# Hybrid attention and state-space layer with modulated norms and gated feed-forward

A Trainium2 kernel in Tile, and a series of changes to it. Each change is traced through the code, then its result is given.

The kernel works through 2048 tokens in four blocks of 512: per block it normalises and modulates the input, projects queries, keys, values, gates and convolved state-space inputs, and parks them in DRAM tiles. The projections and the feed-forward split their operands into high and low F32R halves, three TensorE matmuls per product; the PSUM banks carry tags such as `d` and `st`. Attention and the chunked state-space scan are Python generators in `sides`; `tick` advances the first of them between the yields of the main projection, so their instructions are interleaved as the code is traced. The feed-forward then combines sums and differences of quadrants of its operands before the down projection and the final norm. Tile derives the waits between engines from tile accesses, and tagged pools with fixed `bufs` decide when a new tile may be written.

## The inputs

The reference program's inputs, by name, type and shape:

~~~text
x: float32 [1, 2048, 1024]
c: float32 [1, 1024]
positions: int32 [1, 2048]
w_ada: float32 [1, 1024, 6144]
b_ada: float32 [1, 6144]
norm1_w: float32 [1, 1024]
w_in: float32 [1, 1024, 2312]
conv_w: float32 [1, 4, 1024]
conv_b: float32 [1, 1024]
dt_bias: float32 [1, 8]
a_log: float32 [1, 8]
d_skip: float32 [1, 8]
attn_sinks: float32 [1, 8]
ssm_norm_w: float32 [1, 512]
w_out: float32 [1, 1024, 1024]
norm2_w: float32 [1, 1024]
w_gate_up: float32 [1, 1024, 5632]
w_down: float32 [1, 2816, 1024]
final_norm_w: float32 [1024]
~~~

## The kernel

This version passes the check below. Parts that the changes do not touch are left out, as marked.

~~~python
import math
from contextlib import ExitStack, nullcontext
from itertools import chain
import numpy as np
import concourse.bass as bass
import concourse.tile as tile
from concourse import mybir
from concourse.masks import make_identity
from concourse._compat import with_exitstack
F32 = mybir.dt.float32
F32R = mybir.dt.float32r
I32 = mybir.dt.int32
AF = mybir.ActivationFunctionType
ALU = mybir.AluOpType
P = 128
S = 2048
D = 1024
KT = D // P
T = 512
NB = S // T
NT = T // P
FF = 2816
NF = FF // P
KP = NF // 2
CHUNKS = ((0, 4), (4, 8), (8, 11))
EPS = 1e-6
NEG = -1e30
RAW, SPLIT = 5, 6
TMP, M1, M2, M4 = 8, 3, 8, 4
MIX, MIX2, MIX1, RATIO_UP = 0.78, 1.1, 1.5, 0.75
URGENT = 1000
HALF = 32
ROPE_THETA = 10000.0
TWO_PI_1 = 6.25
TWO_PI_2 = float((np.float32(2 * math.pi - 6.25).view(np.int32) & np.int32(-4096)).view(np.float32))
TWO_PI_3 = float(np.float32(2 * math.pi - TWO_PI_1 - TWO_PI_2))
PI_IN = float(np.nextafter(np.float32(math.pi), np.float32(0)))
ROUND = 1.5 * 2.0 ** 23
@with_exitstack
def hymba_layer(ctx, tc, xT, xtok, pos, wada, wadk, vecs, rows, wq, wkv, wz, wx, wo, wgu, wd, outT):
    nc = tc.nc
    cst = ctx.enter_context(tc.tile_pool(name="cst", bufs=1))
    wt = ctx.enter_context(tc.tile_pool(name="wt", bufs=1))
    fw = ctx.enter_context(tc.tile_pool(name="fw", bufs=1))
    mixing, projecting, widening = ExitStack(), ExitStack(), ExitStack()
    sb = mixing.enter_context(tc.tile_pool(name="mix", bufs=1, side="right"))
    xp = widening.enter_context(tc.tile_pool(name="mxp", bufs=1))
    ip = projecting.enter_context(tc.tile_pool(name="inp", bufs=1, side="right"))
    pp = ctx.enter_context(tc.tile_pool(name="pp", bufs=1, space=bass.MemoryType.PSUM))
    dr = ctx.enter_context(tc.tile_pool(name="dr", bufs=1, space=bass.MemoryType.DRAM))
    def big(tag, bufs, dt=F32, pool=sb):
        return pool.tile([P, T], dt, name=tag, tag=tag, bufs=bufs)
    def pair(tag, bufs, dt=F32R, pool=sb):
        two = pool.tile([P, 2, T], dt, name=tag, tag=tag, bufs=bufs)
        return two[:, 0, :], two[:, 1, :]
    def bank(tag, bufs):
        return pp.tile([P, T], F32, name=tag, tag=tag, bufs=bufs)
    def dense():
        return bank("d", 4)
    def side_bank(i):
        return bank(("am", "at", "sm", "st")[i], 1)
    def tmp():
        return big("t", TMP, pool=fw)
    def sums(pool=fw):
        return big("acc", 1, pool=pool)
    class tiles:
        def __init__(self, pool, n1, n2, n4):
            self.pool, self.n1, self.n2, self.n4 = pool, n1, n2, n4
        def m1(self):
            return small([P, 2 * P], "m1", self.n1, pool=self.pool)
        def m2(self):
            return big("m2", self.n2, pool=self.pool)
        def m4(self):
            return self.pool.tile([P, 2, T], F32R, name="m4", tag="m4", bufs=self.n4)
    common, extra = tiles(sb, M1, M2, M4), tiles(xp, 3, 9, 4)
    def norm_bank():
        return dense()
    def small(shape, name, bufs=2, dt=F32, pool=sb):
        return pool.tile(shape, dt, name=name, tag=name, bufs=bufs)
    def const(shape, name, dt=F32, pool=sb):
        return pool.tile(shape, dt, name=name, tag=name, bufs=1)
# ... lines 82 to 89 left out
    dt_bias, a_log, d_skip, sinks = (row[:, i * 8:(i + 1) * 8] for i in range(4))
    ident = const([P, P], "ident", pool=cst)
    make_identity(nc, ident)
    ones = const([P, P], "ones", pool=cst)
    nc.gpsimd.memset(ones, 1.0)
    invf = const([P, HALF], "invf", pool=ip)
    freqs = np.float32(ROPE_THETA) ** (-np.arange(HALF, dtype=np.float32) / np.float32(HALF))
    for j in range(HALF):
        nc.gpsimd.memset(invf[:, j:j + 1], float(freqs[j]))
    upper = const([P, P], "upper")
    nc.gpsimd.affine_select(out=upper, in_=ones, pattern=[[1, P]], compare_op=ALU.is_ge, fill=0.0,
                            base=0, channel_multiplier=-1)
    later_f = big("s", 3, pool=fw)[:, 0:P]
    nc.gpsimd.affine_select(out=later_f, in_=ones, pattern=[[-1, P]], compare_op=ALU.is_ge, fill=0.0,
                            base=-1, channel_multiplier=1)
    later_r = const([P, P], "later_r", F32R)
    nc.vector.tensor_copy(later_r, later_f)
    later = later_r.bitcast(F32)
    amask = const([P, 3 * P], "amask")
    nc.gpsimd.memset(amask, 0.0)
    for before in (amask[:, 0:P], amask[:, 2 * P:3 * P]):
        nc.gpsimd.affine_select(out=before, in_=before, pattern=[[1, P]], compare_op=ALU.is_ge, fill=NEG, base=-1,
# ... lines 112 to 134 left out
    def ada_loads(batch, ws):
        for w, src in zip(ws, wadk[batch]):
            nc.sync.dma_start(w.rearrange("p h t -> p (h t)"), src)
        return ws
    def ada_products(ws, out, ks):
        for k in ks:
            nc.tensor.matmul(out[0:1, :], ccol[:, k:k + 1], ws[k // 2][:, k % 2, :], start=k == 0, stop=k == KT - 1)
    def ada_columns(out, turned, d):
        line = tmp()[0:1, :]
        nc.scalar.copy(line, out[0:1, :])
# ... lines 145 to 151 left out
    def urgent():
        return tc.high_priority(URGENT)
    def behind(engine):
        traced = nc.cur_bb.bb.instructions
        return tc.issue_after(next(i for i in reversed(traced) if i.engine == engine and i.name not in held_back))
# ... lines 157 to 178 left out
        def work():
            return common.m2()[:, 0:n]
# ... lines 181 to 196 left out
    def rope_tables(angles):
        for dst, r in angles:
            nc.scalar.activation(dst, r, AF.Sin)
    def rsqrt(y, ms, n, eng=nc.vector, tag="rsq", pool=cst):
        scr = small([P, 3, n], tag, 1, pool=pool)
        a, b, xh = (scr[:, i, :] for i in range(3))
        nc.vector.tensor_scalar(a.bitcast(I32), ms.bitcast(I32), 1, None, ALU.logical_shift_right)
        nc.vector.tensor_scalar(y.bitcast(I32), a.bitcast(I32), -1.0, float(0x5F3759DF), ALU.mult, ALU.add)
        if eng is nc.gpsimd:
            eng.tensor_scalar(xh, ms, -0.5, 0.0, ALU.mult, ALU.add)
            for _ in range(3):
                eng.tensor_tensor(a, y, y, ALU.mult)
                eng.tensor_tensor(b, a, xh, ALU.mult)
                eng.tensor_scalar(a, b, 1.0, 1.5, ALU.mult, ALU.add)
                eng.tensor_tensor(y, a, y, ALU.mult)
            return
        for _ in range(3):
            nc.vector.tensor_tensor(a, y, y, ALU.mult)
            nc.vector.scalar_tensor_tensor(b, a, -0.5, ms, ALU.mult, ALU.mult)
            nc.vector.scalar_tensor_tensor(y, b, 1.5, y, ALU.add, ALU.mult)
    split_d = {}
    def weight(src, n, key, store, fresh=False):
        two = wt.tile([P, 2, 528], F32R, name="w", tag="w", bufs=SPLIT)
# ... lines 220 to 223 left out
        raw = wt.tile([P, 528], F32, name="raw", tag="raw", bufs=RAW)
# ... lines 225 to 227 left out
        if store:
            split_d[key] = dr.tile([P, 2, n], F32, name="w_" + "_".join(str(k) for k in key))
            nc.sync.dma_start(split_d[key], two[:, :, :n].bitcast(F32))
        return hi, lo
    def mm3(out, ahi, alo, bhi, blo, first, last):
        nc.tensor.matmul(out, ahi, bhi, start=first, stop=False)
        nc.tensor.matmul(out, ahi, blo, start=False, stop=False)
        mm3.last = nc.tensor.matmul(out, alo, bhi, start=False, stop=last)
    def square_into(acc, x, first, eng=nc.gpsimd, tmp=tmp):
        if first:
            nc.scalar.activation(acc, x, AF.Square)
        else:
            sq = tmp()[:, 0:x.shape[1]]
            nc.scalar.activation(sq, x, AF.Square)
            eng.tensor_tensor(acc, acc, sq, ALU.add)
    def rstd(acc, eng=nc.vector, st=None):
        st, n = norm_bank() if st is None else st, acc.shape[1] // P
        for t in range(n):
            nc.tensor.matmul(st[:, 2 * t:2 * t + 2], acc[:, t * P:(t + 1) * P], ones[:, 0:2], start=True, stop=True)
        return root_of(st, n, eng)
    def root_of(st, n, eng=nc.vector):
        ms = small([P, NT], "ms", 1, pool=cst)[:, 0:n]
        return root_of_sum(ms, n, eng, st[:, 0:2 * n].rearrange("p (t k) -> p t k", k=2)[:, :, 0])
    def root_of_sum(ms, n, eng=nc.vector, total=None):
        nc.vector.tensor_scalar(ms, ms if total is None else total, 1.0 / D, EPS, ALU.mult, ALU.add)
        y = small([P, NT], "rstd", 5, pool=cst)[:, 0:n]
# ... lines 254 to 272 left out
    def spread(y, bc=None, dg=None):
# ... lines 274 to 276 left out
        return bc
    def modulated(x, bc, scale, shift, into):
        nc.vector.scalar_tensor_tensor(x, x, scale, bc, ALU.mult, ALU.mult)
        hi, lo = into
# ... lines 281 to 287 left out
    def halved(two):
        return two[:, 0, :], two[:, 1, :]
    taken = [0]
    def operand():
        group = taken[0] // 4 % 3
        taken[0] += 1
        return pair(f"hl{group}", 4, pool=xp if group == 2 else ip)
# ... lines 295 to 315 left out
    q_d = [dr.tile([P, T], F32, name=f"q{t}") for t in range(S // P)]
    z_d = [dr.tile([P, T], F32, name=f"z{t}") for t in range(S // P)]
    kv_d = [dr.tile([P, 2 * P], F32, name=f"kv{t}") for t in range(S // P)]
    xs_d = [dr.tile([8, P, T], F32, name=f"xs{b}") for b in range(NB)]
    dt_of = {}
    def staged():
        return small([P, 256], "so", 6, pool=ip)
    def rope(dst, src, heads, gt, eng=nc.gpsimd):
        s4 = src.rearrange("p (h two j) -> p h two j", two=2, j=HALF)
        d4 = dst.rearrange("p (h two j) -> p h two j", two=2, j=HALF)
# ... lines 326 to 349 left out
    def queries(b, h):
        yield from two_parts(b, h, "q", wq, lambda part, t, ps: query(b, part, t, ps))
    def query(b, part, t, ps):
        q = staged()
        rope(q, ps, 4, b * NT + t)
        nc.sync.dma_start(q_d[b * NT + t][:, part * 256:part * 256 + 256], q)
    def two_parts(b, h, name, src, done):
        store, banks = b == (0 if name == "z" else 1), [None, None]
        for kh in range(2):
            for part in range(2):
                if kh == 0:
                    banks[part] = [dense(), dense()]
                outs = [banks[part][t // 2][:, t % 2 * 256:t % 2 * 256 + 256] for t in range(NT)]
                for kp in (2 * kh, 2 * kh + 1):
                    whi, wlo = weight(src[part][kp], 512, (f"{name}{part}", kp), store)
                    for e in range(2):
                        k, cs = 2 * kp + e, slice(e * 256, (e + 1) * 256)
                        for t, out in enumerate(outs):
                            ts = slice(t * P, (t + 1) * P)
                            mm3(out, h[k][0][:, ts], h[k][1][:, ts], whi[:, cs], wlo[:, cs],
                                k == 0 and t % 2 == 0, k == KT - 1 and t % 2 == 1)
                    if kp % 2 == 0:
                        yield
                if kh:
                    with urgent():
                        for t, out in enumerate(outs):
                            done(part, t, out)
                yield
    def first_columns(h):
# ... lines 379 to 394 left out
        for t, ps in enumerate(qb):
            q = extra.m2()
            rope(q, ps, 8, t, nc.vector)
            nc.sync.dma_start(q_d[t], q)
    def key_value(b, t, ps, eng=nc.gpsimd):
        kv = staged()
        rope(kv[:, 0:P], ps[:, 0:P], 2, b * NT + t, eng)
        nc.scalar.copy(kv[:, P:2 * P], ps[:, P:2 * P])
        nc.vector.tensor_tensor(dt_of[b][:, t, :], ps[:, 2 * P:2 * P + 8], dt_bias, ALU.add)
        nc.sync.dma_start(kv_d[b * NT + t], kv)
    def keys_values(b, h, halves=(0, 1), bank_of=lambda i: dense()):
        if b and 0 in halves:
            dt_of[b] = small([P, NT, 8], "dt", 3)
        for half in halves:
            for t, ps in (yield from tokens(b, h, "kv", wkv, 264, (2 * half, 2 * half + 1), bank_of)):
                with urgent():
                    key_value(b, t, ps)
            yield
    def convolved(b, h):
        ending = []
        def end(c, cv, o):
            with behind(mybir.EngineType.Activation):
                nc.scalar.activation(o, cv, AF.Tanh)
            with behind(mybir.EngineType.DVE):
                nc.vector.scalar_tensor_tensor(o, o, 1.0, cv, ALU.add, ALU.mult)
            nc.sync.dma_start(xs_d[b][c], o)
        def evicted(c, ps):
            cin = small([P, T + 3], "cin", 2, pool=ip)
            nc.gpsimd.tensor_copy(cin[:, 0:3], halo[:, c, :])
            nc.scalar.copy(cin[:, 3:T + 3], ps)
            nc.gpsimd.tensor_copy(halo[:, c, :], cin[:, T:T + 3])
            cv, o = big("s", 3, pool=fw), big("sx", 2, pool=ip)
            nc.scalar.activation(cv, cin[:, 0:T], AF.Identity, scale=conv_w[:, c, 0:1], bias=conv_b[:, c:c + 1])
            nc.vector.scalar_tensor_tensor(cv, ps, conv_w[:, c, 3:4], cv, ALU.mult, ALU.add)
            nc.scalar.activation(o, cin[:, 1:1 + T], AF.Copy, scale=conv_w[:, c, 1:2])
            nc.vector.scalar_tensor_tensor(o, cin[:, 2:2 + T], conv_w[:, c, 2:3], o, ALU.mult, ALU.add)
            nc.gpsimd.tensor_tensor(cv, cv, o, ALU.add)
            return c, cv, o
        for c in range(8):
            ps = dense()
            for half in range(2):
                if half:
                    if ending:
                        end(*ending.pop())
                    yield
                whi, wlo = weight(wx[c, half], T, ("x", c, half), b == 1)
                for i in range(4):
                    k = 4 * half + i
                    ws = slice(i * P, (i + 1) * P)
                    mm3(ps, whi[:, ws], wlo[:, ws], h[k][0], h[k][1], k == 0, k == KT - 1)
            with urgent():
                ending.append(evicted(c, ps))
            if c == 7:
                end(*ending.pop())
            yield
    def gated(b, h):
        def gate(part, t, ps):
            z, th = staged(), big("s", 3, pool=fw)[:, 0:256]
            nc.scalar.activation(th, ps, AF.Tanh, scale=0.5)
            nc.vector.scalar_tensor_tensor(z, th, 1.0, ps, ALU.add, ALU.mult)
            nc.sync.dma_start(z_d[b * NT + t][:, part * 256:part * 256 + 256], z)
        yield from two_parts(b, h, "z", wz, gate)
    spill = [dr.tile([8, P, T], F32, name=f"mix{b}") for b in range(NB)]
    mid = [dr.tile([8, P, T], F32, name=f"mid{b}") for b in range(NB)]
    carry = {"state": None}
    neg_a = const([P, 8], "neg_a")
    k_ring = const([P, 2, 2, P], "k_ring", F32R)
    v_ring = const([P, 2, P], "v_ring")
    def steps(b):
        x32 = dt_of[b].rearrange("p t h -> p (t h)")
# ... lines 465 to 493 left out
    def bc64(v):
        return v.unsqueeze(2).broadcast_to([P, 8, 64])
    def by_head(x):
        return x.rearrange("p (h d) -> p h d", d=64)
    def attentions(b, m):
        late = []
        def values_of(sms, slots, t):
            got = {}
            def turn(half):
                pT = m.m4().bitcast(F32).rearrange("p h t -> p (h t)").rearrange("p (b j k) -> p b j k", b=4, j=2)
                for j in range(2):
                    transposed(sms[2 * half + j], pT, len(slots), j)
                yield
                if half == 0:
                    got["out"] = m.m2()
                values(got["out"], pT, slots, half)
                if half:
                    nc.sync.dma_start(spill[b][0:4, :, t * P:(t + 1) * P].rearrange("c p t -> p c t"),
                                      got["out"].rearrange("p (c t) -> p c t", c=4))
                yield
            return turn
        def load(t):
            q, kv = m.m2(), m.m1()
            nc.sync.dma_start(kv, kv_d[b * NT + t])
            nc.sync.dma_start(q, q_d[b * NT + t])
            return q, kv
        held, nxt = None, load(0)
        yield
        for t in range(NT):
            gt, (q, kv) = b * NT + t, nxt
            slot = gt % 2
            slots = [0] if gt == 0 else [0, 1]
            mask = amask[:, P:2 * P] if gt == 0 else amask[:, (1 - slot) * P:(3 - slot) * P]
            ps = bank("am", 1)
            nc.tensor.transpose(ps[:, 0:P], kv[:, 0:P], ident)
            nc.scalar.copy(k_ring[:, 0, slot, :], ps[:, 0:P])
            nc.vector.tensor_tensor(k_ring[:, 1, slot, :], ps[:, 0:P], k_ring[:, 0, slot, :].bitcast(F32), ALU.subtract)
            ps = bank("at", 1)
            for j in range(4):
                nc.tensor.transpose(ps[:, j * P:(j + 1) * P], q[:, j * P:(j + 1) * P], ident)
            qT = m.m4()
            qhi, qlo = qT[:, 0, :], qT[:, 1, :]
            nc.scalar.activation(qhi, ps, AF.Copy, scale=0.125)
            nc.vector.scalar_tensor_tensor(qlo, ps, 0.125, qhi.bitcast(F32), ALU.mult, ALU.subtract)
            st = small([P, 4, 8], "ast", 1)
            yield
            sms = []
            for pair_of in range(2):
                sms.extend(scores(m, st, qhi, qlo, slots, mask, pair_of))
                probabilities(st, sms, slots, pair_of)
                if pair_of and t + 1 < NT:
                    nxt = load(t + 1)
                yield
                if held:
                    yield from held(pair_of)
            load_values(kv, slot)
            held = values_of(sms, slots, t)
        for half in range(2):
            yield from held(half)
    def load_values(kv, slot):
        nc.gpsimd.tensor_copy(v_ring[:, slot, :], kv[:, P:2 * P])
    def scores(m, st, qhi, qlo, slots, mask, pair_of):
# ... lines 556 to 607 left out
    def ssds(b, stepping, m):
        def load(t):
            xl = m.m4().bitcast(F32).rearrange("p h t -> p (h t)").rearrange("p (c t) -> p c t", c=8)
            z, ts = m.m2(), slice(t * P, (t + 1) * P)
            nc.sync.dma_start(xl, xs_d[b][:, :, ts].rearrange("c p t -> p c t"))
            nc.sync.dma_start(z, z_d[b * NT + t])
            return [xl[:, c, :] for c in range(8)], z
# ... lines 615 to 619 left out
        def factors(t, g):
            hs, u = slice(4 * g, 4 * g + 4), m.m4()
            uhi, ulo = u[:, 0, :], u[:, 1, :]
            nc.vector.tensor_tensor(uhi.rearrange("p (h l) -> p h l", h=4), ub,
                                    ahi[:, t, hs].bitcast(F32).unsqueeze(2).broadcast_to([P, 4, P]), ALU.mult)
            nc.gpsimd.tensor_tensor(ulo.rearrange("p (h l) -> p h l", h=4), ub,
                                    alo[:, t, hs].unsqueeze(2).broadcast_to([P, 4, P]), ALU.mult)
            return uhi, ulo
        def decays(u, cbt):
            sg = bank("sm", 1)
            nc.tensor.matmul(sg, later_r, u[0], start=True, stop=False)
            nc.tensor.matmul(sg, later_r, u[1], start=False, stop=True)
            dm = m.m2()
            nc.scalar.activation(dm, sg, AF.Exp)
            d3 = dm.rearrange("p (h l) -> p h l", h=4)
            nc.vector.tensor_tensor(d3, d3, cbt.unsqueeze(1).broadcast_to([P, 4, P]), ALU.mult)
            return dm
        def normed(y, rs):
            for g in range(2):
                gs = slice(g * 256, (g + 1) * 256)
                nc.scalar.activation(y[:, gs], y[:, gs], AF.Copy, scale=rs[:, g:g + 1])
        def turned(y, o, ts):
            ps = bank("st", 1)
            for c in range(4):
                nc.tensor.transpose(ps[:, c * P:(c + 1) * P], y[:, c * P:(c + 1) * P], ident)
            o3 = o.rearrange("p (c t) -> p c t", c=4)
            for c in range(4):
                nc.scalar.activation(o3[:, c, :], ps[:, c * P:(c + 1) * P], AF.Copy, scale=snw[:, c:c + 1])
            nc.sync.dma_start(dst[4:8, :, ts].rearrange("c p t -> p c t"), o3)
        for t in range(NT):
            ts = slice(t * P, (t + 1) * P)
            x, z = nxt
            ecs, edte, etot = (ex[:, i, t, :] for i in range(3))
            u = factors(t, 0)
            ps = bank("st", 1)
            for c in range(4):
                nc.tensor.transpose(ps[:, c * P:(c + 1) * P], x[c], ident)
            xdt, xsd, xdte = m.m2(), m.m2(), m.m2()
            nc.vector.tensor_tensor(by_head(xdt), by_head(ps), bc64(dt[:, t, :]), ALU.mult)
            nc.vector.tensor_tensor(by_head(xsd), by_head(ps), bc64(d_skip), ALU.mult)
            nc.gpsimd.tensor_tensor(by_head(xdte), by_head(xdt), bc64(edte), ALU.mult)
            ps = bank("sm", 1)
            for g in range(2):
                nc.tensor.matmul(ps[:, g * P:(g + 1) * P], x[4 + g], x[6 + g], start=True, stop=True)
            cbt = m.m1().rearrange("p (g l) -> p g l", g=2)
            nc.vector.tensor_tensor(cbt, ps[:, 0:2 * P].rearrange("p (g l) -> p g l", g=2),
                                    upper.unsqueeze(1).broadcast_to([P, 2, P]), ALU.mult)
            yield
            ps = bank("st", 1)
            for g in range(2):
                nc.tensor.transpose(ps[:, g * P:(g + 1) * P], x[4 + g], ident)
            btok = m.m1()
            nc.scalar.copy(btok, ps[:, 0:2 * P])
            ms = [decays(u, cbt[:, 0, :])]
            u = factors(t, 1)
            yield
            if out:
                normed(out[0], out[3])
            old = carry["state"]
            if old is not None:
                y = m.m2()
                yo = bank("st", 1)
                for g in range(2):
                    nc.tensor.matmul(yo[:, g * 256:(g + 1) * 256], x[6 + g], old[:, g * 256:(g + 1) * 256],
                                     start=True, stop=True)
                nc.vector.tensor_tensor(by_head(y), by_head(yo), bc64(ecs), ALU.mult)
                nc.gpsimd.tensor_tensor(y, y, xsd, ALU.add)
            else:
                y = xsd
            yield
            if out:
                turned(*out[:3])
            ms.append(decays(u, cbt[:, 1, :]))
            if t + 1 < NT:
                nxt = load(t + 1)
            yield
            st = bank("st", 1)
            for g in range(2):
                nc.tensor.matmul(st[:, g * 256:(g + 1) * 256], btok[:, g * P:(g + 1) * P],
                                 xdte[:, g * 256:(g + 1) * 256], start=True, stop=True)
            new = big("state", 2)
            if old is not None:
                nc.gpsimd.tensor_tensor(by_head(new), by_head(old), bc64(etot), ALU.mult)
                nc.vector.tensor_tensor(new, new, st, ALU.add)
            else:
# ... lines 705 to 713 left out
            ss = small([P, 2], "ss", 1)
            o = m.m2()
            for g in range(2):
                nc.scalar.activation(o[:, g * 256:(g + 1) * 256], y[:, g * 256:(g + 1) * 256], AF.Square,
                                     accum_out=ss[:, g:g + 1])
            nc.vector.tensor_scalar(ss, ss, 1.0 / 256, EPS, ALU.mult, ALU.add)
            rs = small([P, 2], "rs", 2)
            rsqrt(rs, ss, 2, nc.vector if t == NT - 1 else nc.gpsimd, "rss", sb)
            out = (y, o, ts, rs)
            yield
        for _ in range(2):
            yield
        normed(out[0], out[3])
        for _ in range(2):
            yield
        turned(*out[:3])
        yield
    def mixed(b, mix, cs, into):
        got = []
        for c in cs:
            hi, lo = into(c)
            nc.sync.dma_start(lo.bitcast(F32), spill[b][c])
            got.append((hi, lo))
        def split():
            for n, (hi, lo) in enumerate(got):
                nc.scalar.activation(hi, lo.bitcast(F32), AF.Copy)
                nc.vector.tensor_tensor(lo, lo.bitcast(F32), hi.bitcast(F32), ALU.subtract)
                mix.append((hi, lo))
                if n % 2:
                    yield
        return split()
    def out_proj(b, y_of, mix, bank_of, acc, norm=None, each=lambda c: None):
        nxt = load_x(b, 0) if b < 2 else None
        for c in range(KT):
# ... lines 748 to 765 left out
        def root():
            y_of[b] = rstd(acc, st=norm and norm())
# ... lines 768 to 774 left out
    act_d = [{n: dr.tile([KP, P, T], F32, name=f"act{s}_{n}") for n in ("b11", "b21", "b22", "t1", "t2", "t3", "t4")}
             for s in range(2)]
    held = {}
    def halves(x, eng):
        two = wt.tile([P, 2, 528], F32R, name="w", tag="w", bufs=SPLIT)
        hi, lo = two[:, 0, 0:T], two[:, 1, 0:T]
        nc.scalar.activation(hi, x, AF.Copy)
        eng.tensor_tensor(lo, x, hi.bitcast(F32), ALU.subtract)
        return hi, lo
    def load_w(src):
        raw = wt.tile([P, 528], F32, name="raw", tag="raw", bufs=RAW)[:, 0:T]
        nc.sync.dma_start(raw, src)
        return raw
    def operand_tiles(ops, pool, names, bufs=None):
        for n in names:
            ops[n] = [pair("b", bufs or 4 * len(names), pool=pool) for _ in range(4)]
    def fetched_mid(s, k, which):
# ... lines 792 to 795 left out
        return h
    def scaled(s, k, bc, which, h=None):
        h = h or fetched_mid(s, k, which)
        for i, j in which:
# ... lines 800 to 802 left out
    def shifted(into, x, sh):
        hi, lo = into
        nc.scalar.activation(hi, x, AF.Identity, bias=sh)
        nc.vector.scalar_tensor_tensor(lo, x, sh, hi.bitcast(F32), ALU.add, ALU.subtract)
    def kept(into, x, eng=nc.gpsimd):
        hi, lo = into
        nc.scalar.activation(hi, x, AF.Copy)
        eng.tensor_tensor(lo, x, hi.bitcast(F32), ALU.subtract)
    def shift_of(k, i):
        return sh2[:, k + 4 * i:k + 4 * i + 1]
    def operands_first(s, ops, bc, halves=(0, 1)):
        which = [(i, 0) for i in halves]
        x = fetched_mid(s, 0, which)
# ... lines 816 to 826 left out
    scaled_d = [[[dr.tile([P, T], F32, name=f"scaled{s}{i}{k}") for k in range(4)] for i in range(2)] for s in range(2)]
    scaled_01 = [dr.tile([P, T], F32, name=f"scaled01{k}") for k in range(4)]
    def fetched_scaled(src, x=None):
        x = tmp() if x is None else x
        nc.sync.dma_start(x, src)
        return x
    def operands_between(s, ops, bc):
        def load(k):
            return fetched_mid(s, k, ((0, 1),)), fetched_scaled(scaled_d[s][0][k])
        nxt = load(0)
# ... lines 837 to 845 left out
    raw_d = [[dr.tile([P, T], F32, name=f"raw_{n}{k}") for n in ("b22", "t3", "t2", "t4")] for k in range(4)]
    def sums_ahead(s, bc):
        def load(k):
            h = fetched_mid(s, k, ((1, 1),))
            for at, src in (((0, 1), scaled_01[k]), ((0, 0), scaled_d[s][0][k]), ((1, 0), scaled_d[s][1][k])):
                h[at] = fetched_scaled(src)
            return h
# ... lines 853 to 864 left out
        for k in range(4):
            got = summed(k, held.pop(0))
            if k < 3:
                for to, x in zip(raw_d[k], got):
                    nc.sync.dma_start(to, x)
            else:
                sums_ahead.last = dict(zip(("b22", "t3", "t2", "t4"), got))
            yield
            if k < 2:
                held.append(load(k + 2))
                yield
    def operands_kept(ops):
        for n, src in zip(("t2", "t3", "b22", "t4"), (2, 1, 0, 3)):
            got = []
            for k in range(3):
                x = tmp()
                scaled.last = nc.sync.dma_start(x, raw_d[k][src])
                got.append(x)
            for k, x in enumerate((*got, sums_ahead.last[n])):
                if n == "b22":
                    shifted(ops[n][k], x, shift_of(k, 1))
                else:
                    kept(ops[n][k], x, nc.gpsimd if n == "t4" else nc.vector)
    def operands_last(s, ops, bc):
        for k in range(4):
            h = {}
            for i in range(2):
                h[i, 0] = tmp()
                nc.sync.dma_start(h[i, 0], scaled_d[s][i][k])
            h.update(scaled(s, k, bc, ((1, 1), (0, 1))))
            shifted(ops["b22"][k], h[1, 1], shift_of(k, 1))
            t3, t1, t2, t4 = h[1, 1], h[0, 1], h[0, 0], h[1, 0]
            nc.vector.scalar_tensor_tensor(t3, h[1, 1], dsh[:, k:k + 1], h[0, 1], ALU.add, ALU.subtract)
            kept(ops["t3"][k], t3, nc.vector)
            nc.vector.tensor_tensor(t1, h[0, 1], h[0, 0], ALU.subtract)
            kept(ops["t1"][k], t1)
            yield
            nc.vector.scalar_tensor_tensor(t2, h[0, 0], shift_of(k, 0), t3, ALU.add, ALU.add)
            kept(ops["t2"][k], t2, nc.vector)
            nc.vector.scalar_tensor_tensor(t4, h[1, 0], shift_of(k, 1), t2, ALU.add, ALU.subtract)
            kept(ops["t4"][k], t4)
            yield
    def product(out, a, b, first, ks=range(4)):
        for k in ks:
            ks = slice(k * P, (k + 1) * P)
            ahi, alo = a[0][:, ks], a[1][:, ks]
            bhi, blo = b[k]
            nc.tensor.matmul(out, ahi, bhi, start=first and k == 0, stop=False, skip_group_check=True)
            nc.tensor.matmul(out, ahi, blo, start=False, stop=False, skip_group_check=True)
            mm3.last = nc.tensor.matmul(out, alo, bhi, start=False, stop=k == 3, skip_group_check=True)
    def quad(s, f, ops, banks, fresh, behind):
        with tc.issue_after(scaled.last.ins) if behind else nullcontext():
            a11, a21, a22, a12 = (load_w(wgu[f, u, half]) for u, half in ((0, 0), (1, 0), (1, 1), (0, 1)))
        w11 = halves(a11, nc.vector)
        w12 = halves(a12, nc.vector)
        s1, s2, s3, s4 = (big("s", 3, pool=fw) for _ in range(4))
        nc.vector.tensor_tensor(s1, a21, a22, ALU.add)
        nc.vector.tensor_tensor(s2, s1, a11, ALU.subtract)
        ws1 = halves(s1, nc.vector)
        ws2 = halves(s2, nc.vector)
        other = nc.gpsimd if s else nc.vector
        other.tensor_tensor(s3, a11, a21, ALU.subtract)
        ws3 = halves(s3, nc.vector)
        other.tensor_tensor(s4, a12, s2, ALU.subtract)
        ws4 = halves(s4, nc.vector)
        w22 = halves(a22, nc.vector)
        pa, pb, pc, pd = banks
        u2, u3, c22 = tmp(), tmp(), tmp()
        product(pa, w11, ops["b11"], True)
        nc.scalar.activation(u2, pa, AF.Copy)
        yield
        product(pa, w12, ops["b21"], False)
        g1, g2 = tmp(), tmp()
        nc.scalar.activation(g1, pa, AF.Tanh, scale=0.5)
        nc.vector.scalar_tensor_tensor(g1, g1, 1.0, pa, ALU.add, ALU.mult)
        yield
        product(pc, ws1, ops["t1"], True)
        nc.scalar.activation(c22, pc, AF.Copy)
        yield
        turns = ((pb, ws2, "t2", True), (pd, ws3, "t3", True), (pc, ws4, "b22", False), (pa, w22, "t4", True))
        if fresh:
            for k in range(4):
                for out, w, name, new in turns:
                    product(out, w, ops[name], new, (k,))
                if k < 3:
                    yield
# ... lines 951 to 954 left out
        def keep(name, x):
            nc.sync.dma_start(act_d[s][name][f // 2], x)
# ... lines 957 to 990 left out
    sum_d = {n: dr.tile([4, P, KP * P], F32, name=f"wd_{n}") for n in ("s1", "s2", "s3", "s4")}
    first_d = dr.tile([4, P, T], F32, name="first_d")
# ... lines 993 to 1018 left out
    def steps_of(act, src, banks, new, done):
        for c, (lo, hi) in ((c + e, chunk) for c in (0, 2) for chunk in CHUNKS for e in range(2)):
# ... lines 1021 to 1023 left out
            raw = wt.tile([P, 528], F32, name="raw", tag="raw", bufs=RAW)[:, 0:n]
            nc.sync.dma_start(raw, src(c)[:, lo * P:hi * P])
            two = wt.tile([P, 2, 528], F32R, name="w", tag="w", bufs=SPLIT)
# ... lines 1027 to 1037 left out
    class pairs:
        def __init__(self, s):
            self.s, self.x, self.u2, self.u3, self.banks, self.acc = s, {}, {}, {}, {}, {}
            self.pool = None
# ... lines 1042 to 1049 left out
            def of(c):
                return sum_d[src][c] if isinstance(src, str) else wd[c + 4 * src[0], src[1]]
            def gate(i, c):
                return gate2[:, c + 4 * i:c + 4 * i + 1]
            def added(i, j, c, y):
                x = self.x[i, j, c]
                nc.vector.scalar_tensor_tensor(x, y, gate(i, c), x, ALU.mult, ALU.add)
            def spilled(i, j, c):
                nc.sync.dma_start(mid[2 * s + j][c + 4 * i], self.x.pop((i, j, c)))
# ... lines 1059 to 1109 left out
        def tiles(self, j):
            return [self.x[i, j, c] for i in range(2) for c in range(4)]
        def last(self, act, of, gate):
# ... lines 1113 to 1119 left out
            def ready(c):
                for lo, hi in CHUNKS:
                    n = (hi - lo) * P
                    raw = wt.tile([P, 528], F32, name="raw", tag="raw", bufs=RAW)[:, 0:n]
# ... lines 1124 to 1127 left out
                    kept_w[c, lo] = w0, w1
            def summed(part, x, first, end):
                for t in range(m):
                    nc.tensor.matmul(accs[part][:, 2 * t:2 * t + 2], x[:, t * P:(t + 1) * P], ones[:, 0:2],
# ... lines 1132 to 1169 left out
            drain(ends[1])
    def final(b, x2, ts, acc, last=False):
        pool = final.pool
        y = rstd(acc[:, ts], st=side_bank(2)) if b < NB - 1 else quick_root(acc, ts.stop // P - ts.start // P, pool)
# ... lines 1174 to 1188 left out
    def drain(side):
        for _ in side:
            pass
    def opening():
# ... lines 1193 to 1209 left out
        def fetched(kp):
            raws = [wt.tile([P, 528], F32, name="raw", tag="raw", bufs=RAW)[:, 0:n] for n in (T, T, 528)]
# ... lines 1212 to 1219 left out
        def reduced(i, w):
            nc.vector.tensor_tensor_reduce(w, w, csil, 0.5, b_ada[:, i:i + 1], ALU.mult, ALU.add, mod[:, i:i + 1])
        def scale_of(d):
            nc.vector.scalar_tensor_tensor(scl1[:, d:d + 1], mod[:, 8 + d:9 + d], 1.0, n1w[:, d:d + 1],
                                           ALU.add, ALU.mult)
# ... lines 1225 to 1228 left out
        def pair_ready(kp, raws):
            ds, ws, xs = (2 * kp, 2 * kp + 1), [], []
            for raw in raws:
                two = wt.tile([P, 2, 528], F32R, name="w", tag="w", bufs=SPLIT)
# ... lines 1233 to 1252 left out
        for _ in range(4):
            taken[0] += 1
            spare.append(ip.tile([P, 2, T], F32R, name="hl0", tag="hl0", bufs=4).bitcast(F32))
# ... lines 1256 to 1303 left out
    y_of, sides, due, pending, ada_rest = {}, [], [0.0], [], []
    def tick(ratio):
        for entry in list(pending):
            entry[0] -= 1
            if entry[0] == 0:
                pending.remove(entry)
                entry[1]()
        if ada_rest:
            next(ada_rest[0], None)
        due[0] += ratio
        while due[0] >= 1.0:
            due[0] -= 1.0
            with urgent():
                while sides and next(sides[0], sides) is sides:
                    sides.pop(0)
    def beside(main, ratio):
        for i, _ in enumerate(main):
            yield i
            tick(ratio(i) if callable(ratio) else ratio)
    def run(main, ratio):
        drain(beside(main, ratio))
    def finish(last):
        while last in sides:
            if next(sides[0], sides) is sides:
                sides.pop(0)
# ... lines 1329 to 1342 left out
    def norm_ahead(b, at):
# ... lines 1344 to 1347 left out
        return h
    def take(g, n):
        for _ in range(n):
            next(g)
    with tc.manual_schedule(engines={mybir.EngineType.PE}):
# ... lines 1353 to 1377 left out
        ada_rest.append(rest)
        run(queries(2, h), MIX2)
        run(keys_values(2, h), MIX2)
        prepared(2)
        nxt = norm_ahead(3, (8, 13, 22, 34, 37))
        run(convolved(2, h), MIX2)
        finish(mix0)
        mix = []
        g = gated(2, h)
        take(g, 4)
        for _ in range(4):
            tick(MIX2)
        split = mixed(0, mix, range(KT), lambda c: operand())
        for _ in beside(g, MIX1):
            next(split, None)
        drain(split)
        run(out_proj(0, y_of, mix, lambda c: dense(), sums()), MIX1)
        h = nxt
        run(queries(3, h), MIX1)
        run(keys_values(3, h), MIX1)
        mix, conv, begun = [], convolved(3, h), 0
        while mix1 in sides:
            take(conv, 1)
            tick(1.0)
            begun += 1
        sides.append(attentions(2, common))
        widening.close()
        early = ctx.enter_context(ExitStack())
        bp = early.enter_context(tc.tile_pool(name="b0", bufs=1, reuse_waits="tile"))
        split = mixed(1, mix, range(KT), lambda c: pair("b", 12, pool=bp))
        ops = {}
        operand_tiles(ops, bp, ("b11",), 12)
        for i in range(6):
            if i >= begun - 2:
                take(conv, 1)
            tick(0.5)
            if i > 1:
                next(split, None)
            if i == 1:
                dg = diagonal(y_of[0])
            if i == 3:
# ... lines 1419 to 1440 left out
        drain(rest)
    sides.extend([attentions(3, common), ssds(2, stepping[2], common), ssds(3, stepping[3], common)])
    projecting.close()
    def quads(s, ops, banks, behind, before_last=None):
        for f in range(NF):
            if before_last and f == NF - 1:
                before_last()
            yield from quad(s, f, ops, banks(f), f == 0, f == behind)
    bp = early.enter_context(tc.tile_pool(name="b0l", bufs=1, reuse_waits="tile"))
    operand_tiles(ops, bp, ("b22", "t3", "t2", "t4"))
    main = quads(0, ops, lambda f: [dense() for _ in range(4)], 1)
    next(main)
    operands_kept(ops)
    for _ in beside(main, lambda i: RATIO_UP if i >= 6 else 0):
        if not sides:
            break
    finish(sides[-1] if sides else None)
    mixing.close()
    outputs = ExitStack()
    op = outputs.enter_context(tc.tile_pool(name="op", bufs=1, side="right", reuse_waits="tile"))
    mixes, ops = {2: [], 3: []}, {}
    def output(b, bank_of, each=lambda c: None):
        yield from out_proj(b, y_of, mixes[b], bank_of, sums(op), lambda: side_bank(2), each)
# ... lines 1464 to 1485 left out
    def last_operands():
        bcs = [spread(y_of[2 + j], bc=side_bank(j)) for j in range(2)]
        yield from operands_last(1, ops, bcs)
# ... lines 1489 to 1492 left out
    dn = ctx.enter_context(tc.tile_pool(name="dn", bufs=1, reuse_waits="tile"))
    down0, down1 = pairs(0), pairs(1)
    def ring(s, name, pool, n):
        act = []
        return act, (act.append(x) for x in tokens_of(s, name, pool, n))
    with tc.tile_pool(name="b1", bufs=1, reuse_waits="tile") as bp, ExitStack() as late:
# ... lines 1499 to 1511 left out
        bp = late.enter_context(tc.tile_pool(name="b1l", bufs=1, reuse_waits="tile"))
# ... lines 1513 to 1525 left out
        sums_of = weight_sums(ctx.enter_context(tc.tile_pool(name="wsum", bufs=1, side="right", reuse_waits="tile")))
# ... lines 1527 to 1533 left out
    dn2 = ctx.enter_context(tc.tile_pool(name="dn2", bufs=1, reuse_waits="tile"))
# ... lines 1535 to 1550 left out
_OUTS = [((1, S, D), "float32")]
def _layout(x, c, positions, w_ada, b_ada, norm1_w, w_in, conv_w, conv_b, dt_bias, a_log, d_skip, attn_sinks,
            ssm_norm_w, w_out, norm2_w, w_gate_up, w_down, final_norm_w):
    a = np.ascontiguousarray
# ... lines 1555 to 1570 left out
    def moving(m, n):
        return m.reshape(4, 2, P, -1, n).transpose(3, 0, 2, 1, 4).reshape(-1, 4, P, 2 * n)
# ... lines 1573 to 1575 left out
    def chunks(m, n):
        return m.reshape(2, 4, P, n, P).transpose(3, 0, 2, 1, 4).reshape(n, 2, P, 512)
# ... lines 1578 to 1585 left out
def build(nc, arrays):
    args = [nc.dram_tensor(f"in_{n}_dram", v.shape, mybir.dt.from_np(v.dtype), kind="ExternalInput").ap()
            for n, v in arrays.items()]
    out = nc.dram_tensor("out_0_dram", (NB, KT, P, T), F32, kind="ExternalOutput").ap()
# ... lines 1590 to 1601 left out
~~~

## The check

Each version is built for the chip and then run in the instruction-level simulator with its race detector on. The run must end, and the outputs must be finite and agree with the reference within bounds. A version can fail by a data race (a PSUM bank conflict among them), a semaphore race, a deadlock, NaN or inf, wrong values, a read of memory that it has not written, or a refusal by the build. The simulator fills memory that was never written with NaN and refuses most reads of bytes that still belong to an earlier tile. Tile gives a tile its slot at its first write; tiles of one tag take their slots in the order in which the code first writes them, while other ready work may be reordered; a deadlock over slots is found when the kernel is built.

## Change 1, to the kernel above

~~~diff
--- before.py
+++ after.py
@@ -27,7 +27,7 @@
 NEG = -1e30
 RAW, SPLIT = 5, 6
 TMP, M1, M2, M4 = 8, 3, 8, 4
-MIX, MIX2, MIX1, RATIO_UP = 0.78, 1.1, 1.5, 0.75
+MIX, MIX2, MIX1, RATIO_UP = 0.78, 1.1, 1.25, 0.75
 URGENT = 1000
 HALF = 32
 ROPE_THETA = 10000.0
@@ -675,6 +675,9 @@
             yield
             if out:
                 normed(out[0], out[3])
+            ms.append(decays(u, cbt[:, 1, :]))
+            if t + 1 < NT:
+                nxt = load(t + 1)
             old = carry["state"]
             if old is not None:
                 y = m.m2()
@@ -685,14 +688,12 @@
                 nc.vector.tensor_tensor(by_head(y), by_head(yo), bc64(ecs), ALU.mult)
                 nc.gpsimd.tensor_tensor(y, y, xsd, ALU.add)
             else:
-                y = xsd
+                y = m.m2()
+                nc.gpsimd.tensor_copy(y, xsd)
             yield
             if out:
                 turned(*out[:3])
-            ms.append(decays(u, cbt[:, 1, :]))
-            if t + 1 < NT:
-                nxt = load(t + 1)
-            yield
+                yield
             st = bank("st", 1)
             for g in range(2):
                 nc.tensor.matmul(st[:, g * 256:(g + 1) * 256], btok[:, g * P:(g + 1) * P],
@@ -1408,7 +1409,7 @@
         ops = {}
         operand_tiles(ops, bp, ("b11",), 12)
         for i in range(6):
-            if i >= begun - 2:
+            if i >= begun:
                 take(conv, 1)
             tick(0.5)
             if i > 1:
~~~

The change lowers `MIX1`, moves the second `decays` and the next `load` in `ssds` ahead of `y`, gives the first `y` its own `m2` tile, makes one yield conditional, and compares `i` with `begun`. Two things are to be checked: whether `dm`, `z` and `y` can all get `m2` slots before `turned` releases the previous `y` and `o`, and whether `conv` is never advanced past its last yield.

The roomier set, `tiles(xp, 3, 9, 4)`, has nine `m2` slots. In trip `t = 1`, `out` owns the previous `y` and `o`: two. `z`, `xdt`, `xsd` and `xdte` make six and the first `dm` seven. The moved lines now write the second `dm`, eight, and the next `z`, nine. The new `y` is the tenth. Its first write, `nc.vector.tensor_tensor(by_head(y), by_head(yo), bc64(ecs), ALU.mult)`, is also the reader that frees `yo` from the single `st` bank.

`turned(*out[:3])` releases the previous `y` and `o`, but its `ps = bank("st", 1)` comes after `yo`. So `y` waits for `turned`, `turned` waits for the bank, and the bank waits for the write of `y`. `xsd` is read after that write, `xdte` by matmuls into a later `st` bank, `xdt`, `z` and both `dm` serve the end of the trip, and the next `z` serves the next trip. The circle stays closed.

`convolved` has 16 yields. The six-step loop takes only where `i >= begun`, so it never carries the count past six. The build stops at the slots.

Verdict: it deadlocks.

Result: the version deadlocked.

~~~text
DeadlockException: Deadlock detected!
Tile m1_5029 (needed by I-5030, InstDMACopy from kernel.py::517) is waiting for a slot of tag 'm1' (without tag= or offset=, a tile's tag is its name) of pool 'mix' (bufs=3); all of that tag's slots are held by m1_2145, m1_3103, m1_4777.
Tile dtv_2611 (needed by I-2628, InstTensorScalarPtr from kernel.py::480) is waiting for a slot of tag 'dtv' (without tag= or offset=, a tile's tag is its name) of pool 'mix' (bufs=1); all of that tag's slots are held by dtv_998.
Tile m2_3141 (needed by I-3145, InstTensorTensor from kernel.py::688) is waiting for a slot of tag 'm2' (without tag= or offset=, a tile's tag is its name) of pool 'mxp' (bufs=9); all of that tag's slots are held by m2_2491, m2_2494, m2_2808, m2_2915, m2_2916, m2_2917, m2_3033, m2_3134, m2_3138.
[cut]
~~~

## Change 2, to the kernel above

~~~diff
--- before.py
+++ after.py
@@ -27,7 +27,7 @@
 NEG = -1e30
 RAW, SPLIT = 5, 6
 TMP, M1, M2, M4 = 8, 3, 8, 4
-MIX, MIX2, MIX1, RATIO_UP = 0.78, 1.1, 1.5, 0.75
+MIX, MIX2, MIX1, RATIO_UP = 0.78, 1.1, 1.25, 0.75
 URGENT = 1000
 HALF = 32
 ROPE_THETA = 10000.0
@@ -412,24 +412,24 @@
             yield
     def convolved(b, h):
         ending = []
-        def end(c, cv, o):
+        def end(c, cv, th, o):
             with behind(mybir.EngineType.Activation):
-                nc.scalar.activation(o, cv, AF.Tanh)
+                nc.scalar.activation(th, cv, AF.Tanh)
             with behind(mybir.EngineType.DVE):
-                nc.vector.scalar_tensor_tensor(o, o, 1.0, cv, ALU.add, ALU.mult)
+                nc.vector.scalar_tensor_tensor(o, th, 1.0, cv, ALU.add, ALU.mult)
             nc.sync.dma_start(xs_d[b][c], o)
         def evicted(c, ps):
             cin = small([P, T + 3], "cin", 2, pool=ip)
             nc.gpsimd.tensor_copy(cin[:, 0:3], halo[:, c, :])
             nc.scalar.copy(cin[:, 3:T + 3], ps)
             nc.gpsimd.tensor_copy(halo[:, c, :], cin[:, T:T + 3])
-            cv, o = big("s", 3, pool=fw), big("sx", 2, pool=ip)
+            cv, th, o = big("s", 3, pool=fw), big("s", 3, pool=fw), big("sx", 2, pool=ip)
             nc.scalar.activation(cv, cin[:, 0:T], AF.Identity, scale=conv_w[:, c, 0:1], bias=conv_b[:, c:c + 1])
             nc.vector.scalar_tensor_tensor(cv, ps, conv_w[:, c, 3:4], cv, ALU.mult, ALU.add)
-            nc.scalar.activation(o, cin[:, 1:1 + T], AF.Copy, scale=conv_w[:, c, 1:2])
-            nc.vector.scalar_tensor_tensor(o, cin[:, 2:2 + T], conv_w[:, c, 2:3], o, ALU.mult, ALU.add)
-            nc.gpsimd.tensor_tensor(cv, cv, o, ALU.add)
-            return c, cv, o
+            nc.scalar.activation(th, cin[:, 1:1 + T], AF.Copy, scale=conv_w[:, c, 1:2])
+            nc.vector.scalar_tensor_tensor(th, cin[:, 2:2 + T], conv_w[:, c, 2:3], th, ALU.mult, ALU.add)
+            nc.gpsimd.tensor_tensor(cv, cv, th, ALU.add)
+            return c, cv, th, o
         for c in range(8):
             ps = dense()
             for half in range(2):
@@ -672,9 +672,15 @@
             nc.scalar.copy(btok, ps[:, 0:2 * P])
             ms = [decays(u, cbt[:, 0, :])]
             u = factors(t, 1)
-            yield
             if out:
                 normed(out[0], out[3])
+            yield
+            if out:
+                turned(*out[:3])
+                yield
+            ms.append(decays(u, cbt[:, 1, :]))
+            if t + 1 < NT:
+                nxt = load(t + 1)
             old = carry["state"]
             if old is not None:
                 y = m.m2()
@@ -686,12 +692,6 @@
                 nc.gpsimd.tensor_tensor(y, y, xsd, ALU.add)
             else:
                 y = xsd
-            yield
-            if out:
-                turned(*out[:3])
-            ms.append(decays(u, cbt[:, 1, :]))
-            if t + 1 < NT:
-                nxt = load(t + 1)
             yield
             st = bank("st", 1)
             for g in range(2):
@@ -721,11 +721,9 @@
             rsqrt(rs, ss, 2, nc.vector if t == NT - 1 else nc.gpsimd, "rss", sb)
             out = (y, o, ts, rs)
             yield
-        for _ in range(2):
-            yield
+        yield
         normed(out[0], out[3])
-        for _ in range(2):
-            yield
+        yield
         turned(*out[:3])
         yield
     def mixed(b, mix, cs, into):
@@ -1395,12 +1393,10 @@
         h = nxt
         run(queries(3, h), MIX1)
         run(keys_values(3, h), MIX1)
-        mix, conv, begun = [], convolved(3, h), 0
-        while mix1 in sides:
-            take(conv, 1)
-            tick(1.0)
-            begun += 1
+        mix = []
+        finish(mix1)
         sides.append(attentions(2, common))
+        conv = convolved(3, h)
         widening.close()
         early = ctx.enter_context(ExitStack())
         bp = early.enter_context(tc.tile_pool(name="b0", bufs=1, reuse_waits="tile"))
@@ -1408,8 +1404,7 @@
         ops = {}
         operand_tiles(ops, bp, ("b11",), 12)
         for i in range(6):
-            if i >= begun - 2:
-                take(conv, 1)
+            take(conv, 1)
             tick(0.5)
             if i > 1:
                 next(split, None)
~~~

The change gives `convolved` a separate `th` from tag `s`, runs `turned` before the second `decays` and the new `y` in `ssds`, and finishes `mix1` before `conv` starts. Two things are to be checked: whether the three `s` slots suffice while `cv` and `th` stay live from `evicted` to `end`, and whether the reordered `m2` first writes and `st` banks always find a slot that earlier work releases.

Tag `s` has three slots. `evicted` first writes `cv` and `th`, two of them. `end` for that `c` is traced at `half` 1 of the next `c`, ahead of the next `evicted`, and for `c == 7` at once. Its Tanh rewrites `th` and its `scalar_tensor_tensor` reads both into `o`, whose tag `sx` has two slots freed by the store to `xs_d`. Neither instruction needs a new `s` slot. The next `cv` takes the third slot and the next `th` one that `end` frees, so three suffice.

In `ssds`, `turned(*out[:3])` now precedes the second `decays`, `load` and `y`. It needs no new `m2` tile, and its `st` bank follows the one that `nc.scalar.copy(btok, ps[:, 0:2 * P])` empties. It therefore releases the previous `y` and `o` unaided. Then `z`, `xdt`, `xsd`, `xdte`, two `dm`, the next `z` and `y` make eight, which even `M2` = 8 holds. Writing `y` frees `yo`'s bank for the state, and the add after it frees `xsd` for the new `o`.

The loop takes six of the 16 yields of `conv`, so no `next` there meets an ended generator.

Verdict: it passes the check.

Result: the version passed the check.

## Change 3, to the kernel above

~~~diff
--- before.py
+++ after.py
@@ -27,7 +27,7 @@
 NEG = -1e30
 RAW, SPLIT = 5, 6
 TMP, M1, M2, M4 = 8, 3, 8, 4
-MIX, MIX2, MIX1, RATIO_UP = 0.78, 1.1, 1.5, 0.75
+MIX, MIX2, MIX1, RATIO_UP = 0.78, 1.1, 1.25, 0.75
 URGENT = 1000
 HALF = 32
 ROPE_THETA = 10000.0
@@ -675,6 +675,9 @@
             yield
             if out:
                 normed(out[0], out[3])
+            ms.append(decays(u, cbt[:, 1, :]))
+            if t + 1 < NT:
+                nxt = load(t + 1)
             old = carry["state"]
             if old is not None:
                 y = m.m2()
@@ -689,10 +692,7 @@
             yield
             if out:
                 turned(*out[:3])
-            ms.append(decays(u, cbt[:, 1, :]))
-            if t + 1 < NT:
-                nxt = load(t + 1)
-            yield
+                yield
             st = bank("st", 1)
             for g in range(2):
                 nc.tensor.matmul(st[:, g * 256:(g + 1) * 256], btok[:, g * P:(g + 1) * P],
@@ -1408,7 +1408,7 @@
         ops = {}
         operand_tiles(ops, bp, ("b11",), 12)
         for i in range(6):
-            if i >= begun - 2:
+            if i >= begun:
                 take(conv, 1)
             tick(0.5)
             if i > 1:
~~~

The change lowers `MIX1`, issues the second `decays` and the next `load` in `ssds` before `y` is formed, makes one yield conditional on `out`, and starts the later `conv` takes at `begun`. Two things are to be checked: whether the takes from `conv` stay within its yields, and whether `y` can get its `m2` slot while `yo` holds bank `st` and `turned` has yet to read `out`.

`convolved` yields twice for each of eight `c`, 16 in all. The `while` loop takes `begun` of them, and the six-step loop takes one more only where `i >= begun`, that is `6 - begun` or none. That second loop never carries the count past six, so it does not overrun the generator.

For the scan, `tiles(xp, 3, 9, 4)` gives nine `m2` slots, the larger of the two sets. At `t = 1` they go to the previous `y` (the `xsd` of trip 0) and `o`, to `z`, `xdt`, `xsd`, `xdte` and the first `dm`, and, by the moved lines, to the second `dm` and the next `z`. All nine are taken when `y = m.m2()` needs a tenth.

`yo` has filled the only `st` bank, and its reader is the multiply that first writes `y`. `turned` has the reads of `out` that free two slots, but its transposes need the `st` bank after `yo`. `y` waits for `turned`, `turned` for the bank, the bank for `y`. The rest are due for reads later in this trip or the next, so no slot comes free.

Verdict: it deadlocks.

Result: the version deadlocked.

~~~text
DeadlockException: Deadlock detected!
Tile m1_5027 (needed by I-5028, InstDMACopy from kernel.py::517) is waiting for a slot of tag 'm1' (without tag= or offset=, a tile's tag is its name) of pool 'mix' (bufs=3); all of that tag's slots are held by m1_2145, m1_3101, m1_4775.
Tile dtv_2609 (needed by I-2626, InstTensorScalarPtr from kernel.py::480) is waiting for a slot of tag 'dtv' (without tag= or offset=, a tile's tag is its name) of pool 'mix' (bufs=1); all of that tag's slots are held by dtv_998.
Tile m2_3139 (needed by I-3143, InstTensorTensor from kernel.py::688) is waiting for a slot of tag 'm2' (without tag= or offset=, a tile's tag is its name) of pool 'mxp' (bufs=9); all of that tag's slots are held by m2_2188, m2_2491, m2_2806, m2_2913, m2_2914, m2_2915, m2_3031, m2_3132, m2_3136.
[cut]
~~~
